# A change to a kernel

A Trainium2 kernel in raw Bass. Each change is traced through the code before it is run; then its result is given, and at the end why.

## The inputs

From the reference program:

~~~python
D_MODEL = 1024
BATCH = 1
SEQ = 256
DEPTH = 1
CHUNK = 128
N_SGU_GROUPS = 8
SGU_WIDTH = D_MODEL
SGU_GROUP_DIM = SGU_WIDTH // N_SGU_GROUPS
N_HEADS = 8
HEAD_DIM = 128
ATTN_WIDTH = N_HEADS * HEAD_DIM
Q_BLOCK = 128
D_FF = -(-8 * D_MODEL // (3 * 256)) * 256
EPS = 1e-6
_IN_SIZES = (SGU_WIDTH, SGU_WIDTH, ATTN_WIDTH, ATTN_WIDTH, ATTN_WIDTH, D_MODEL, D_MODEL, N_HEADS)
IN_WIDTH = sum(_IN_SIZES)
IN_SPLITS = tuple(int(s) for s in np.cumsum(_IN_SIZES)[:-1])
GRID_W = 64
N_MEM = 256
HEAD_DIM_2 = 64
MIX_WIDTH = D_MODEL
POOL_WIDTH = MIX_WIDTH // 4
POOL_WINDOWS = (2, 4, 8, 16)
POOL_GROUP = POOL_WIDTH // len(POOL_WINDOWS)
MLSTM_WIDTH = MIX_WIDTH // 4
MLSTM_HEADS = MLSTM_WIDTH // HEAD_DIM_2
MLSTM_CHUNK = 128
MLSTM_CONV = 5
ATTN_Q_WIDTH = MIX_WIDTH // 2
ATTN_Q_HEADS = ATTN_Q_WIDTH // HEAD_DIM_2
ATTN_KV_HEADS = ATTN_Q_HEADS // 4
ATTN_KV_WIDTH = ATTN_KV_HEADS * HEAD_DIM_2
ROPE_THETA = 10000.0
IN_COLS = sum(IN_SPLITS_2)
CA_HEADS = 4
N_EXPERTS = 16
def setup_inputs(seed=0):
    out = dict(first_inputs(seed))
    for name, value in second_inputs(seed + 1).items():
        if name != "x":
            out[name + "_2"] = value
    return out
def setup_inputs(seed=0):
    import zlib
    import numpy as np
    out = dict(_drawn_inputs(seed))
    spreads = {}
    factors = {'norm_mix_g_2': 2.904,
     'pool_scale_2': 4.181,
     'mlstm_norm_g_2': 6.765,
     'q_norm_g_2': 8.0,
     'k_norm_g_2': 8.0,
     'norm_mem_g_2': 8.0,
     'norm_ffn_g_2': 3.372}
    for name, (base, spread) in spreads.items():
        noise = np.random.default_rng([zlib.crc32(name.encode()), seed]).standard_normal(out[name].shape)
        drawn = base * np.exp(spread * noise) if base else spread * noise
        out[name] = jnp.asarray(drawn.astype(out[name].dtype))
    for name, factor in factors.items():
        out[name] = (out[name] * factor).astype(out[name].dtype)
    return out
~~~

## The kernel

This version passes the check below. Parts that the changes do not touch are left out, as marked.

~~~python
from contextlib import ExitStack
import numpy as np
import concourse.bass as bass
from concourse import mybir
F32 = mybir.dt.float32
F32R = mybir.dt.float32r
ALU = mybir.AluOpType
ACT = mybir.ActivationFunctionType
AX = mybir.AxisListType
P = 128
TOK, D = 256, 1024
TT = TOK // P
KT = D // P
NC = 512
# ... lines 15 to 26 left out
NE, CAP, EFF = 16, 32, 2048
# ... lines 28 to 35 left out
BODY = 2
# ... lines 37 to 92 left out
def build(nc, A, out):
    ctx = ExitStack()
    with ctx:
# ... lines 96 to 98 left out
        def sig(name):
            if name not in sems:
                sems[name] = ctx.enter_context(nc.semaphore(name))
            return sems[name]
# ... lines 103 to 119 left out
        with ExitStack() as parts:
            for region, width, dt in (("ring", SLOTS * SLOT, F32), ("split", 4 * HALF, F32R), ("big", 3 * TT * D, F32R),
# ... lines 122 to 126 left out
                as_f32r[region] = parts.enter_context(nc.sbuf_tensor(f"{region}_r", [P, width], dt))
# ... lines 128 to 133 left out
        round_r, c_pair, m_pair = (as_f32r[region] for region in ("round", "c_pair", "m_pair"))
# ... lines 135 to 156 left out
        def R(name, w=P, parts=P, off=0):
            return round_r[0:parts, RCOL[name] + off:RCOL[name] + off + w]
        ident = C("ident")
# ... lines 160 to 252 left out
        psB = ctx.enter_context(nc.psum_tensor("psB", [P, 4, NC], F32))
# ... lines 254 to 263 left out
        def add(name, parts, halves=None):
# ... lines 265 to 278 left out
        def add_cols(name, w, c0, n=NC, halves=None):
# ... lines 280 to 379 left out
        def _(sp):
            sp.dma_start(ident, A["consts"][:, 0:P]).then_inc(sig("ident_vecs_loaded"), 16)
# ... lines 382 to 407 left out
            def expert_load(n, e=None):
# ... lines 409 to 422 left out
                if s is None:
                    for i, count, dst in SPREAD:
                        c0, c1 = int(i * NC), int((i + count) * NC)
                        sp.dma_start(dst, src[:, c0:c1]).then_inc(expert_signal(n, True), 16)
# ... lines 427 to 441 left out
            sp.wait_ge(*lo_signal(pieces["wo"][-1][0]))
# ... lines 443 to 446 left out
            sp.wait_ge(sig("piece_used"), pieces["wo"][0][0] + 1)
            expert_load(8)
            after_slot(sp, "wo")
# ... lines 450 to 471 left out
        def _(pe):
# ... lines 473 to 546 left out
            def feat_major_wide(ps, name, tag=None):
                for b in range(2):
# ... lines 549 to 555 left out
                    for f in range(2):
# ... lines 557 to 560 left out
                        if tag and b == 0 and f == 0:
                            for i, x_ready in enumerate(("xh_ready", "xl_ready")):
                                for k in range(KT):
                                    pe.wait_ge(sig(x_ready), SPLIT_TURNS.index(tag) * 4 + k // 2 + 1)
                                    pe.matmul(dst[:, i * TOK:(i + 1) * TOK], hi[:, k, fs], HTS[i][:, k, :],
                                              start=(i == 0 and k == 0), stop=False, skip_group_check=True)
                        else:
                            for k in range(KT):
                                pe.matmul(dst, hi[:, k, fs], HTW[:, k, :], start=(k == 0), stop=False, skip_group_check=True)
                        if f == 0:
                            pe.wait_ge(*lo_signal(n))
                        for k in range(KT):
                            ins = pe.matmul(dst[:, 0:TOK], lo[:, k, fs], HTS[0][:, k, :], start=False, stop=(k == KT - 1),
                                            skip_group_check=True)
                    ins.then_inc(sig("piece_used"), 1)
            def keep_warm(spare, n, src=None):
                for _ in range(n):
                    pe.matmul(spare, ident, C("le", spare.shape[1]) if src is None else src, start=True, stop=True)
            def gate_partials(first, n, ps, tag=None):
                for i, x_ready in enumerate(("xh_ready", "xl_ready")):
                    for k in range(KT):
# ... lines 582 to 584 left out
                        ins = pe.matmul(ps[c:c + 32, 0, 0:TOK], GATE_W[:, o:o + 32], HTS[i][:, k, :].bitcast(F32),
                                        start=(i == 0 and k < 4), stop=(i == 1 and k >= 4), skip_group_check=True)
                return ins
            def transposes(tag, src, made=None, tiles=range(KT)):
                for t in range(TT):
# ... lines 590 to 595 left out
                    for k in tiles:
                        ins = pe.transpose(psB[:, k // 2, (k % 2) * TOK + t * P:(k % 2) * TOK + (t + 1) * P],
                                           src[:, t, k * P:(k + 1) * P], ident)
                        if t == TT - 1 and k % 2 == 1:
                            ins.then_inc(sig("turned"), 1)
            def turn_tile(tag, ps, t, x_ready):
                for k in range(KT):
                    pe.wait_ge(sig(x_ready), 2 * t + k // (KT // 2) + 1)
                    ins = pe.transpose(ps[:, k // 2, (k % 2) * TOK + t * P:(k % 2) * TOK + (t + 1) * P],
                                       X[:, t, k * P:(k + 1) * P], ident)
                    if k % 2 == 1 and t == 1:
                        ins.then_inc(sig("turned"), 1)
            def warm_up(n):
                for _ in range(n):
                    pe.matmul(psA[:, 1, 0:TOK], c_pair[:, 0:P], c_pair[:, :], start=True, stop=True)
# ... lines 611 to 613 left out
            pe.transpose(psA[:, 0, 0:NROW], VROWS, C("ident", NROW, NROW)).then_inc(sig("cols_tr"), 1)
# ... lines 615 to 651 left out
            def scores1(grp):
                for b in range(4):
# ... lines 654 to 656 left out
                        pe.wait_ge(sig("consts_rounded"), 1)
                        pe.wait_ge(sig("c_ready"), 1)
                        pe.wait_ge(sig("k_ready"), 1)
                        pe.wait_ge(sig("q_ready"), 1)
                    else:
                        pe.wait_ge(sig("p1_exp"), 4)
                        pe.wait_ge(sig("k_ready"), 2)
                    for t in range(TT):
# ... lines 665 to 672 stand in the diff
                if grp == 1:
                    pe.wait_ge(sig("pt1_ready"), 1)
                    pe.wait_ge(sig("yb_ready"), 1)
                for b in range(4):
                    h = 4 * grp + b
                    for j in range(3):
                        ins = pe.transpose(psB[:, b, j * P:(j + 1) * P], PB[:, h, j * P:(j + 1) * P], ident)
                ins.then_inc(sig("pt1_tr"), 1)
# ... lines 681 to 766 left out
            upper = [(0, 2, le2[:, hi_t]), (1, 2, C("le")), (1, 3, ler2[:, hi_t]), (0, 3, C("le_rev")), (1, 0, ident), (0, 1, C("anti"))]
            both = [(0, 2, le2, slice(0, TOK)), (1, 3, ler2, slice(0, TOK)), (1, 2, C("le"), hi_t), (0, 3, C("le_rev"), hi_t)]
            lower = [(0, 2, le2[:, lo_t]), (1, 3, ler2[:, lo_t]), (0, 0, ident), (1, 1, C("anti"))]
            for i in range(6):
                if i < 4:
                    t, c, m, cs = both[i]
                    pe.matmul(psB[0:8, 2, cs], GPv[:, t, c, :], m, start=(i == 0), stop=(i == 3), skip_group_check=True)
                    t, c, m = lower[i]
                    pe.matmul(psB[32:40, 0, lo_t], GPv[:, t, c, :], m, start=(i == 0), stop=(i == 3), skip_group_check=True)
                t, c, m = upper[i]
                ins = pe.matmul(psB[64:72, 0, hi_t], GPv[:, t, c, :], m, start=(i == 0), stop=(i == 5), skip_group_check=True)
# ... lines 778 to 780 left out
            for t in range(TT):
                ins = pe.transpose(psB[:, 0, t * P:(t + 1) * P], ROWS4[:, t * P:(t + 1) * P], ident)
            ins.then_inc(sig("tk8_tr"), 1)
            tok_major_split(0, "mvo", rows=(1,))
            def ml_products(pair):
# ... lines 786 to 793 left out
                ins.then_inc(sig("ml_mm"), 1)
            def ml_masks(h):
                ps = ML_SPREAD[h % 2]
                if h >= 2:
                    pe.wait_ge(sig("ex_ready"), 2 * (h - 1))
                for d, mask in enumerate(("neg_lt", "neg_gt")):
                    r = M_PAIR[d]
                    sel = R("sel", P, P, (4 * d + h) * P)
# ... lines 802 to 811 stand in the diff
                for d in range(2):
                    base = d * 130
                    a = AM[h % 2][:, d, :]
                    if d == 0:
                        parts = [(0, [(0, 0)]), (1, [(P, 0), (TOK, 1)])]
                    else:
                        parts = [(0, [(0, 0), (P, 1)]), (1, [(TOK, 1)])]
                    for t, terms in parts:
                        for i, (c0, s) in enumerate(terms):
                            ins = pe.matmul(products[:, base + t * 65:base + (t + 1) * 65], a[:, c0:c0 + P],
# ... lines 822 to 838 left out
            for b in range(2):
                for part in range(2):
                    cs = slice(part * TOK, (part + 1) * TOK)
                    for j, x, w, _ in passes("akvup", b, HTS, count=(part == 0)):
                        for t in range(TT):
                            for k in range(h):
                                ins = pe.matmul(psA[:, 2 + part, t * TOK:(t + 1) * TOK], x[:, b * h + k, t * P:(t + 1) * P], w[:, k, cs],
                                                start=(b == 0 and j == 0 and t == 0 and k == 0), stop=(b == 1 and j == 2 and k == h - 1),
                                                skip_group_check=True)
# ... lines 848 to 853 left out
            for i in range(4):
                for t in range(TT):
                    ins = pe.transpose(psB[:, i // 2, (i % 2) * TOK + t * P:(i % 2) * TOK + (t + 1) * P], RQ[:, t, i, :], ident)
# ... lines 857 to 860 left out
            for i in range(2):
                for s in range(TT):
                    for b in range(2):
                        g = 2 * i + b
                        ins = pe.matmul(psA[64 * b:64 * b + 64, 0, i * TOK:(i + 1) * TOK], UP[:, s, g * 64:(g + 1) * 64], band[:, g, s, :],
                                        start=(s == 0), stop=(s == 1), skip_group_check=True)
            ins.then_inc(sig("pool_mm"), 1)
            pe.wait_ge(sig("rope_ready"), 3)
            for t in range(TT):
                ins = pe.transpose(psB[:, 2, t * P:(t + 1) * P], RQ[:, t, 4, :], ident)
# ... lines 871 to 886 left out
            def at_turn(i):
# ... lines 888 to 891 left out
                for g in range(AT_KV):
                    pe.wait_ge(sig("p2_ready"), 2 * i + g + 1)
                    for t in range(TT):
                        for k in range(2):
                            ins = pe.transpose(psB[:, 2 + g, k * TOK + t * P:k * TOK + (t + 1) * P],
                                               P2[:, 2 * (i % 2) + g, t, k * P:(k + 1) * P], ident)
                    ins.then_inc(sig("pt2_tr"), 1)
            def at_values(i):
                pe.wait_ge(sig("pt2_ready"), 2 * i + 2)
                for k in range(2):
                    for g in range(AT_KV):
                        ins = pe.matmul(psB[64 * g:64 * g + 64, 2, 0:TOK], AV[:, k, g * 64:(g + 1) * 64], PT2[:, g, k, :],
                                        start=(k == 0), stop=(k == 1), skip_group_check=True)
# ... lines 905 to 967 left out
            for t in range(TT):
                for i in range(2):
                    ins = pe.transpose(psB[:, 0, i * TOK + t * P:i * TOK + (t + 1) * P], YM[:, t, i * P:(i + 1) * P], ident)
# ... lines 971 to 974 left out
            def turn_last(t, ks):
                for k in ks:
                    ins = pe.transpose(turned_last(t, k // 2)[:, (k % 2) * P:(k % 2 + 1) * P], X[:, t, k * P:(k + 1) * P], ident)
                    if k % 2 == 1:
                        ins.then_inc(sig("turned"), 1)
            def residual_sum(c, t, half):
                sl = slice(half * TOK, (half + 1) * TOK)
                return pe.matmul(psA[:, 2 * c + t, sl], ident, X[:, t, c * NC + sl.start:c * NC + sl.stop], start=(half == 0), stop=(half == 1),
                                 skip_group_check=True)
# ... lines 984 to 996 left out
            def ca_turn(h):
# ... lines 998 to 1000 left out
                for t in range(TT):
                    for k in range(2):
                        ins = pe.transpose(psA[:, 2 + h % 2, k * TOK + t * P:k * TOK + (t + 1) * P],
                                           P3[:, h, t, k * P:(k + 1) * P], ident)
# ... lines 1005 to 1013 left out
            def ca_out(h):
                n = pieces["wo"][h // 2][0]
                w_hi, w_lo = ((W_HI, W_LO)[i][n % 2].rearrange("p (k n) -> p k n", k=2) for i in range(2))
                if h % 2 == 0:
                    if h == 0:
                        assert where["wo"] == used[0]
# ... lines 1020 to 1064 left out
            for k in range(KT):
                wait_h("n5", k, 1)
                j = k % 4
                ins = pe.matmul(psB[32 * j:32 * j + 32, 0, 0:TOK], WR[:, k, :], HT5[:, k, :],
                                start=(k < 4), stop=(k >= 4), skip_group_check=True)
# ... lines 1070 to 1079 left out
            for t in range(TT):
                ins = pe.transpose(psB[0:NE, 1, t * P:(t + 1) * P], AFF[:, t, :], ident)
# ... lines 1082 to 1088 left out
            for t in range(TT):
                ins = pe.transpose(psB[:, 2, t * NE:(t + 1) * NE], TKW[:, t * P:(t + 1) * P], C("ident", NE, NE))
# ... lines 1091 to 1096 left out
            def gather(c0, bank=3, ks=range(KT)):
                for k in ks:
                    for t in range(TT):
                        ins = pe.matmul(psB[:, bank, TOK + k * CAP:TOK + (k + 1) * CAP], XN[:, t, k * P:(k + 1) * P],
                                        SEL[:, t, c0:c0 + CAP] if type(c0) is int else SEL[:, t, bass.ds(c0, CAP)], start=(t == 0), stop=(t == 1))
# ... lines 1102 to 1109 left out
            def expert_pair(e=None):
                for q in range(BODY):
# ... lines 1112 to 1124 left out
                    for k in range(GU_SLOTS):
# ... lines 1126 to 1139 left out
                        if k == 3:
# ... lines 1141 to 1143 left out
                            for t in range(TT):
                                ins = pe.matmul(psB[:, 3, t * P:(t + 1) * P], GSC[:, t, :, :].rearrange("p r n -> p (r n)"),
                                                ident, start=True, stop=True)
# ... lines 1147 to 1161 left out
                    for j in range(DN_SLOTS):
                        if end and 0 < j < DN_SLOTS - 1:
                            keep_warm(psB[:, 3, 0:TOK], j)
                        for c2 in range(2):
# ... lines 1166 to 1169 left out
                            for n in range(2):
                                for r in range(2):
                                    c = 2 * c2 + r
                                    g = 2 * n + r
                                    if w[2 * c + n] is None:
                                        for h in range(2):
                                            ins = pe.matmul(psB[32 * g:32 * g + 32, 2, h * TOK:(h + 1) * TOK],
                                                            HTE[:, c, 32 * j:32 * j + 32], SPREAD[h - 2][2],
                                                            start=False, stop=False, skip_group_check=True)
                                        continue
                                    ins = pe.matmul(psB[32 * g:32 * g + 32, 2, :], HTE[:, c, 32 * j:32 * j + 32], w[2 * c + n],
                                                    start=(j == 0 and c2 == 0), stop=(j == DN_SLOTS - 1 and c2 == 1),
                                                    skip_group_check=True)
                        ins.then_inc(sig("slot_used"), 1)
                    pe.wait_ge(sig("e_dn"), pair_count(e, BODY, q + 1))
                    for n, t in LAST_SUMS:
                        pe.matmul(psA[:, 2 * n + t, :], GC[64 * n:64 * n + 64, t, :], DN[64 * n:64 * n + 64, :],
                                  start=False, stop=True, skip_group_check=True).then_inc(sig("sums"), 1)
# ... lines 1188 to 1192 left out
        def _(act):
# ... lines 1194 to 1200 left out
            def stream_square(x_ready, i, junk):
                t, c0, n = ((0, 0, D), (1, 0, NC), (1, NC, NC))[i]
                act.wait_ge(sig(x_ready), i + 2)
                a.activation(junk[i], X[:, t, c0:c0 + n], ACT.Square, accum_out=SS[:, i:i + 1]).then_inc(sig("squares"), 1)
            def split_hi(name, b=None):
                for n, view in pieces[name] if b is None else pieces[name][b:b + 1]:
                    i = where[name]
                    act.wait_ge(loaded_sem(i), loaded_no(i))
                    if n >= 2:
                        act.wait_ge(sig("piece_used"), n - 1)
                    a.copy(W_HI[n % 2].rearrange("p (k n) -> p k n", k=view.shape[1]), view).then_inc(sig("hi_ready"), 1)
# ... lines 1212 to 1223 left out
            a.activation(junkA[:, 0:1], c_pair[:, 0:1].bitcast(F32), ACT.Square)
# ... lines 1225 to 1230 left out
            split_hi("vs0", 1)
# ... lines 1232 to 1239 left out
            split_hi("vs1")
            act.wait_ge(sig("root_ready"), 1)
            from_pair(0, "vs", VS, ACT.Gelu_apprx_tanh, "vs_gelu")
            split_hi("u0")
# ... lines 1244 to 1246 left out
            a.copy(R("ident"), ident).then_inc(sig("consts_rounded"), 1)
# ... lines 1248 to 1252 left out
            split_hi("u1")
            from_pair(0, "u", YA, ACT.Gelu_apprx_tanh, "u_gelu")
            split_hi("ga0")
            from_pair(1, "u", YA, ACT.Gelu_apprx_tanh, "u_gelu")
            split_hi("ga1")
            from_pair(0, "ga", SG, ACT.Sigmoid, "ga_sig")
            split_hi("q0")
# ... lines 1260 to 1263 left out
            split_hi("q1", 0)
            part_of("q", 0, QT)
            split_hi("q1", 1)
            split_hi("k0", 0)
            part_of("q", 1, QT)
            split_hi("k0", 1)
            split_hi("k1", 0)
            part_of("k", 0, KTt)
            split_hi("k1", 1)
            split_hi("va0", 0)
            part_of("k", 1, KTt)
            split_hi("va0", 1)
# ... lines 1276 to 1288 left out
            split_hi("va1")
            exp1(1)
            split_hi("gb0")
            turned1(0)
            split_hi("gb1")
            act.wait_ge(sig("yag_ready"), 2)
            from_pair(0, "gb", SG, ACT.Sigmoid, "gb_sig")
            split_hi("wout0", 0)
# ... lines 1297 to 1300 left out
            split_hi("wout0", 1)
            operand_hi("mg", banks=(2, 3))
            split_hi("wout1")
# ... lines 1304 to 1310 left out
            split_hi("gu0", 0)
            post_squares(1)
            split_hi("gu0", 1)
# ... lines 1314 to 1323 left out
            for c in range(N_GU):
# ... lines 1325 to 1329 left out
                split_hi(f"gu{c + 1}" if c + 1 < N_GU else "down0", 0)
# ... lines 1331 to 1336 left out
                split_hi(f"gu{c + 1}" if c + 1 < N_GU else "down0", 1)
            for i in range(4, FFT, 4):
                split_hi(f"down{i // 4}")
# ... lines 1340 to 1345 left out
            split_hi("mqk")
# ... lines 1347 to 1365 left out
            split_hi("mvo", 0)
            taps(1)
            split_hi("mvo", 1)
# ... lines 1369 to 1371 left out
            split_hi("aq", 0)
# ... lines 1373 to 1383 left out
            def ml_exp(h):
                ps = ML_SPREAD[h % 2]
                for d in range(2):
                    act.wait_ge(sig("ml_mm"), 5 * (h // 2) + (d + 1, d + 4)[h % 2])
                    if h >= 2:
                        act.wait_ge(sig("am_ready"), 2 * (h - 2) + d + 1)
                    for s in range(TT):
                        c0, n = ((0, TOK), (TOK, P))[s] if d == 0 else ((0, P), (P, TOK))[s]
                        col = (2 * d + s) * 8 + 4 * d + h
                        ins = a.activation(EX[h % 2][:, d, c0:c0 + n], ps[:, d, c0:c0 + n], ACT.Exp, bias=TK8[:, col:col + 1])
# ... lines 1394 to 1396 left out
            split_hi("aq", 1)
            split_hi("akvup", 0)
# ... lines 1399 to 1401 left out
            for t in range(TT):
# ... lines 1403 to 1405 left out
                if t == 0:
                    split_hi("akvup", 1)
            act.wait_ge(sig("mvo_ready"), 1)
            a.activation(OG, OG, ACT.Sigmoid).then_inc(sig("mvo_ready"), 1)
            split_hi("w2b", 0)
# ... lines 1411 to 1449 left out
            split_hi("w2b", 1)
# ... lines 1451 to 1463 left out
            split_hi("wq", 0)
# ... lines 1465 to 1467 left out
            split_hi("wq", 1)
# ... lines 1469 to 1485 left out
            def ca_out(h):
                act.wait_ge(sig("pv3_mm"), h + 1)
                a.copy(OCS[0][:, h, :], psA[:, h % 2, 0:TOK]).then_inc(sig("oc_ready"), 1)
            ca_queries(0)
            ca_queries(1)
            split_hi("wo", 0)
            ca_exp(0)
            ca_queries(2)
            ca_exp(1)
            ca_queries(3)
            ca_turned(0)
            ca_exp(2)
            ca_turned(1)
            ca_out(0)
            ca_exp(3)
            ca_turned(2)
            ca_out(1)
            split_hi("wo", 1)
            ca_turned(3)
            ca_out(2)
            ca_out(3)
            stream_square("x4_ready", 0, SQ5)
            tile_copies("n5", 0, HT5)
            stream_square("x4_ready", 1, SQ5)
            tile_copies("n5", 1, HT5)
            stream_square("x4_ready", 2, SQ5)
            act.wait_ge(sig("lg_ready"), 2)
            for t in range(TT):
                ins = a.activation(AFF[:, t, :], psB[:, 2, t * NE:(t + 1) * NE], ACT.Exp, bias=T_a[:, t:t + 1], scale=RR[:, t:t + 1],
# ... lines 1515 to 1538 left out
        def _(pool):
# ... lines 1540 to 1551 left out
            pool.dma_start(gain[:, 0:D], A["sgu_norm_g"].to_broadcast([P, D])).then_inc(sig("gain_loaded"), 16)
# ... lines 1553 to 1555 left out
            pool.dma_start(gain2, A["mix_post_g"].to_broadcast([P, D])).then_inc(sig("gain_loaded"), 16)
            pool.dma_start(brow, A["rows"].to_broadcast([P, NBROW])).then_inc(sig("small_loaded"), 16)
# ... lines 1558 to 1561 left out
            pool.dma_start(gain[:, 0:D], A["ffn_post_g"].to_broadcast([P, D])).then_inc(sig("gain_loaded"), 16)
# ... lines 1563 to 1568 left out
            def split_lo(name, b=None):
                for n, view in pieces[name] if b is None else pieces[name][b:b + 1]:
                    shape = dict(k=view.shape[1])
                    pool.wait_ge(sig("hi_ready"), n + 1)
                    nc.gpsimd.tensor_tensor(W_LO[n % 2].rearrange("p (k n) -> p k n", **shape), view,
                                            W_HI[n % 2].bitcast(F32).rearrange("p (k n) -> p k n", **shape), ALU.subtract).then_inc(lo_signal(n)[0], 1)
            root("post2")
            root("n3")
            split_lo("mqk")
            pool.wait_ge(sig("aq_gained"), 1)
            pr = QK[:, 1, 0:AT_H, :].rearrange("p h (n two) -> p h n two", two=2)
            cs = [C(nm, 32, P, 32).rearrange("p (a n) -> p a n", a=1).to_broadcast([P, AT_H, 32]) for nm in ("cos", "sin")]
# ... lines 1581 to 1586 left out
            for i in range(2):
                for g in range(AT_KV):
                    o = RQ[:, 1, 0:4, 64 * g:64 * g + 64].rearrange("p i (n two) -> p i n two", two=2)[:, :, :, i]
                    a, b = (turned[2 * i + j][:, 4 * g:4 * g + 4, :] for j in range(2))
                    ins = nc.gpsimd.tensor_tensor(o, a, b, (ALU.subtract, ALU.add)[i])
# ... lines 1592 to 1596 left out
            pool.dma_start(gain[:, 0:D], A["final_norm_g_2"].rearrange("(a n) -> a n", a=1).to_broadcast([P, D])).then_inc(sig("gain_loaded"), 16)
# ... lines 1598 to 1600 left out
        def _(dve):
            v = nc.vector
            chain = [0]
            def link(ins):
                chain[0] += 1
                ins.then_inc(sig("dve_chain"), 1)
                dve.wait_ge(sig("dve_chain"), chain[0])
# ... lines 1608 to 1610 left out
            def norm_rows(tag):
                link(v.tensor_tensor_reduce(XN[:, 1, :], X[:, 1, :], X[:, 1, :], 1.0, 0.0, ALU.mult, ALU.add, SS[:, 1:2]))
                dve.wait_ge(sig("squares"), NORMS.index(tag) + 1)
                root(v.tensor_scalar(VV[:, 0:2], SS[:, 0:2], 1.0 / D, EPS, ALU.mult, ALU.add), tag)
                for t in range(TT):
                    v.tensor_scalar(XN[:, t, :], X[:, t, :], RR[:, t:t + 1], None, ALU.mult).then_inc(sig("rows_normed"), 1)
            def split_lo(name, b=None):
                for n, view in pieces[name] if b is None else pieces[name][b:b + 1]:
                    shape = dict(k=view.shape[1])
                    dve.wait_ge(sig("hi_ready"), n + 1)
                    v.tensor_tensor(W_LO[n % 2].rearrange("p (k n) -> p k n", **shape), view,
                                    W_HI[n % 2].bitcast(F32).rearrange("p (k n) -> p k n", **shape), ALU.subtract).then_inc(sig("lo_ready"), 1)
# ... lines 1623 to 1633 left out
            def post_norm(n, ps, g, halves, loaded, done_name):
# ... lines 1635 to 1640 left out
                link(v.tensor_tensor(VV[:, 0:2], SS[:, 0:2], SS[:, 2:4], ALU.add))
                root(v.tensor_scalar(VV[:, 0:2], VV[:, 0:2], 1.0 / D, EPS, ALU.mult, ALU.add), f"post{n}")
                for t in range(TT):
                    ins = v.scalar_tensor_tensor(X[:, t, :], XN[:, t, :], RR[:, t:t + 1], X[:, t, :], ALU.mult, ALU.add)
                ins.then_inc(sig(done_name), 1)
                dve.wait_ge(sig(done_name), 1)
            v.memset(c_pair[:, :].bitcast(F32), 0.0).then_inc(sig("pair_zeroed"), 1)
# ... lines 1648 to 1657 left out
            split_lo("vs0", 0)
            operand_lo("n1", ROW["mix_pre_g"], banks=(2, 3))
            split_lo("vs0", 1)
            dve.wait_ge(sig("squares"), 1)
            v.tensor_scalar(VV[:, 0:2], SS[:, 0:2], 1.0 / D, EPS, ALU.mult, ALU.add).then_inc(sig("mean_ready"), 1)
            dve.wait_ge(sig("root_ready"), 1)
            for t in range(TT):
                v.tensor_scalar(DG[:, t, :], ident, R1[:, t:t + 1], None, ALU.mult).then_inc(sig("rows_normed"), 1)
            split_lo("vs1")
            dve.wait_ge(sig("consts_loaded"), 16 * 2)
            v.tensor_tensor(WT, WS,
                            C("le").rearrange("p (a t) -> p a t", a=1).to_broadcast([P, H1, P]), ALU.mult).then_inc(sig("wT_ready"), 1)
            split_lo("u0", 0)
            dve.wait_ge(sig("f_mm"), 1)
            v.tensor_copy(FT, psB[:, 0, 0:TOK]).then_inc(sig("f_copied"), 1)
            split_lo("u0", 1)
# ... lines 1674 to 1677 left out
            link(v.tensor_scalar(z, z, bf_col[:, 0:1], None, ALU.add))
# ... lines 1679 to 1687 left out
            root(v.tensor_scalar(VV[:, 0:2], MV[:, :, 1], EPS, None, ALU.add), "ln")
            split_lo("u1", 0)
# ... lines 1690 to 1693 left out
            split_lo("u1", 1)
# ... lines 1695 to 1698 left out
            link(v.tensor_tensor_scan(CN, z, z, 0.0, ALU.add, ALU.max))
            link(v.tensor_copy(c_pair[0:H1, :], CN))
            v.tensor_tensor(c_pair[LO_ROW:PAIR_ROWS, :], CN, c_pair[0:H1, :].bitcast(F32), ALU.subtract).then_inc(sig("c_ready"), 1)
            split_lo("ga0", 0)
            split_lo("ga0", 1)
            for t in range(TT):
                dve.wait_ge(sig("mix_mm"), t + 1)
                dve.wait_ge(sig("u_gelu"), 2)
                for g in range(H1):
                    r = ROW["b_spatial"] + g
                    ya = YA[:, t, g * P:(g + 1) * P]
                    ins = v.scalar_tensor_tensor(ya, psB[:, 2 * t + g // 4, (g % 4) * P:(g % 4 + 1) * P], cols[:, r:r + 1], ya,
                                                 ALU.add, ALU.mult)
                ins.then_inc(sig("ya_mix"), 1)
                split_lo("ga1", t)
            for c in range(2):
# ... lines 1715 to 1718 left out
                split_lo(f"q{c}")
            per_token = RB.rearrange("p (a n) -> p a n", a=1).to_broadcast([P, 4, TOK])
            for c in range(2):
                dve.wait_ge(sig("part_copied"), c + 1)
                q = QT[:, 4 * c:4 * c + 4, :]
                link(v.tensor_tensor(q, q, (psB, psA)[c][:, :, 0:TOK], ALU.add))
                v.scalar_tensor_tensor(q, q, P ** -0.5, per_token, ALU.mult, ALU.mult).then_inc(sig("q_ready"), 1)
                split_lo(f"k{c}")
            def copy_k(c):
                dve.wait_ge(sig("part_copied"), 2 + c + 1)
                keys = KTt[:, 4 * c:4 * c + 4, :]
                link(v.tensor_tensor(keys, keys, (psB, psA)[c][:, :, 0:TOK], ALU.add))
# ... lines 1731 to 1736 stand in the diff
            def copy_va(c):
                after_slot(dve, f"va{c}")
                for t in range(TT):
                    ins = v.tensor_scalar(VA[:, t, c * NC:(c + 1) * NC], psA[:, 2 * c + t, :], R1[:, t:t + 1], None, ALU.mult)
                ins.then_inc(sig("va_ready"), 1)
            def gated(grp):
                dve.wait_ge(sig("pv1_mm"), grp + 1)
                dve.wait_ge(sig("gb_sig"), grp + 1)
# ... lines 1745 to 1752 left out
                v.tensor_tensor(YA[:, :, sl], YA[:, :, sl], SG[:, :, sl], ALU.add).then_inc(sig("yb_ready"), 1)
            copy_k(0)
            split_lo("va0", 0)
            copy_k(1)
            split_lo("va0", 1)
            max1(0)
            split_lo("va1")
            copy_va(0)
            max1(1)
            split_lo("gb0")
# ... lines 1763 to 1765 left out
            split_lo("gb1")
            gated(0)
            split_lo("wout0", 0)
            operand_lo("mg", banks=(0, 1))
            gated(1)
            split_lo("wout0", 1)
            operand_lo("mg", banks=(2, 3))
            split_lo("wout1")
            split_lo("gu0", 0)
            post_norm(1, psA, gain2, ("wout0", "wout1"), 2, "x1_ready")
            norm_rows("n2")
            split_lo("gu0", 1)
            operand_lo("n2", ROW["ffn_pre_g"])
            for c in range(N_GU):
                ps, hid = (psA, psB)[c % 2], SIL[:, c % 2, :, :]
                dve.wait_ge(sig("silu_ready"), 3 * c + 1)
                v.tensor_tensor(hid, hid, ps[:, 0:2, 0:TOK], ALU.add).then_inc(sig("gate_summed"), 1)
                split_lo(f"gu{c + 1}" if c + 1 < N_GU else "down0", 0)
                dve.wait_ge(sig("silu_ready"), 3 * c + 3)
                link(v.tensor_tensor(UPS, UPS, ps[:, 2:4, 0:TOK], ALU.add))
# ... lines 1786 to 1789 left out
                split_lo(f"gu{c + 1}" if c + 1 < N_GU else "down0", 1)
            for i in range(4, FFT, 4):
                split_lo(f"down{i // 4}")
# ... lines 1793 to 1797 left out
            v.tensor_tensor(w, w, g.rearrange("p (k a) -> p k a", a=1).to_broadcast([P, KT, NE]), ALU.mult).then_inc(sig("wr_ready"), 1)
# ... lines 1799 to 1804 left out
            link(v.tensor_tensor(gz, psB[:, 1, 0:32].rearrange("p (t h) -> p t h", t=TT),
                                 gb_bc.rearrange("p (a h) -> p a h", a=1).to_broadcast([P, TT, 16]), ALU.add))
# ... lines 1807 to 1815 left out
            def conv(b):
                dve.wait_ge(sig("first_tap"), b + 1)
                for j in range(1, CONV):
                    for c in (2 * b, 2 * b + 1):
                        r = ROW["mlstm_conv_w_2"] + j * 4 + c
                        ins = v.scalar_tensor_tensor(QM[:, c, :], CQ[:, c, j:j + TOK], cols[:, r:r + 1], QM[:, c, :], ALU.mult, ALU.add)
# ... lines 1822 to 1825 left out
            split_lo("mvo", 0)
# ... lines 1827 to 1837 left out
            split_lo("mvo", 1)
# ... lines 1839 to 1842 left out
            split_lo("aq", 0)
            def ml_decay(h):
                products = ML_PRODUCT[h % 2]
                dve.wait_ge(sig("ml_mm"), 5 * (h // 2) + 3)
                for d in range(2):
# ... lines 1848 to 1854 left out
                    for c0, s0, n in pieces:
                        ins = v.scalar_tensor_tensor(AM[h % 2][:, d, c0:c0 + n], products[:, s0:s0 + n], ML_D ** -0.5,
                                                     EX[h % 2][:, d, c0:c0 + n], ALU.mult, ALU.mult)
# ... lines 1858 to 1863 left out
            split_lo("aq", 1)
# ... lines 1865 to 1868 left out
            split_lo("akvup", 0)
            ml_keep(2)
            ml_keep(3)
            def rope(pr, even, odd, cs, RTv):
                for par, outs in enumerate((even, odd)):
                    v.tensor_tensor(RTv[0], pr[0], cs[par], ALU.mult)
                    link(v.tensor_tensor(RTv[1], pr[1], cs[1 - par], ALU.mult))
                    op = ALU.subtract if par == 0 else ALU.add
                    for o, sel in outs:
                        ins = v.tensor_tensor(o, sel(RTv[0]), sel(RTv[1]), op)
# ... lines 1879 to 1881 left out
            for t in (1, 0):
                if t == 0:
                    dve.wait_ge(sig("q2_squares"), 1)
                v.tensor_tensor(QK[:, t, 0:AT_H, :], psA[:, t, :].rearrange("p (h d) -> p h d", d=AT_D),
                                qg_bc.rearrange("p (a d) -> p a d", a=1).to_broadcast([P, AT_H, AT_D]), ALU.mult).then_inc(sig("aq_gained"), 1)
            split_lo("akvup", 1)
            for t in range(TT):
                dve.wait_ge(sig("q2_squares"), t + 1)
                ins = v.tensor_reduce(VV[:, 10 * t:10 * t + AT_H], RQ[:, t, 0:4, :].rearrange("p i (g d) -> p (i g) d", d=AT_D), AX.X, ALU.add)
            ins.then_inc(sig("aq_ready"), 1)
            dve.wait_ge(sig("aq_ready"), 1)
            v.tensor_scalar(VV_T[:, :, 0:AT_H], VV_T[:, :, 0:AT_H], 1.0 / AT_D, EPS, ALU.mult, ALU.add).then_inc(sig("mean_ready"), 1)
            dve.wait_ge(sig("aq_gained"), 2)
            pr = QK[:, 0, 0:AT_H, :].rearrange("p h (n two) -> p h n two", two=2)
            cs = [C(nm, 32).rearrange("p (a n) -> p a n", a=1).to_broadcast([P, AT_H, 32]) for nm in ("cos", "sin")]
# ... lines 1897 to 1900 left out
            for t in range(TT):
                ins = v.tensor_tensor(KK[:, t, :, :], KK[:, t, :, :],
                                      kg_bc.rearrange("p (a d) -> p a d", a=1).to_broadcast([P, AT_KV, AT_D]), ALU.mult)
# ... lines 1904 to 1907 left out
            for t in range(TT):
                ins = v.tensor_reduce(VV[:, 10 * t + AT_H:10 * t + 10], RQ[:, t, 4, :].rearrange("p (g d) -> p g d", d=AT_D), AX.X, ALU.add)
            link(ins)
            v.tensor_scalar(VV_T[:, :, AT_H:10], VV_T[:, :, AT_H:10], 1.0 / AT_D, EPS, ALU.mult, ALU.add).then_inc(sig("mean_ready"), 1)
            for t in range(TT):
                pr = KK[:, t, :, :].rearrange("p h (n two) -> p h n two", two=2)
                cs = [C(nm, 32, P, 32 * t).rearrange("p (a n) -> p a n", a=1).to_broadcast([P, AT_KV, 32]) for nm in ("cos", "sin")]
# ... lines 1915 to 1920 left out
            for t in range(TT):
                ks = RQ[:, t, 4, :].rearrange("p (h d) -> p h d", d=AT_D)
                ins = v.tensor_tensor(ks, ks, RS[:, 10 * t + 8:10 * t + 10].rearrange("p (h a) -> p h a", a=1).to_broadcast([P, AT_KV, AT_D]), ALU.mult)
# ... lines 1924 to 1943 left out
            def ml_out(step):
# ... lines 1945 to 1954 left out
                elif step == 1:
                    link(v.tensor_tensor(OM16[:, :, 0:64], OM16[:, :, 0:64],
                                         RR[:, 0:16].rearrange("p (a o) -> p a o", o=1).to_broadcast([P, 16, 64]), ALU.mult))
                elif step == 2:
                    for t in range(TT):
                        ins = v.tensor_tensor(YM[:, t, :].rearrange("p (h d) -> p h d", d=64), OM[:, :, 0, t, 0:64], OM[:, :, 1, t, 0:64], ALU.add)
                    link(ins)
                    link(v.tensor_tensor(sq, ey, ey, ALU.mult))
                elif step == 3:
                    link(v.tensor_reduce(MLV[:, 0:8], sq, AX.X, ALU.add))
                    v.tensor_scalar(MLV[:, 0:8], MLV[:, 0:8], 1.0 / ML_D, EPS, ALU.mult, ALU.add).then_inc(sig("mean_ready"), 1)
                elif step == 4:
                    dve.wait_ge(sig("root_ready"), list(ROOTS).index("ml") + 1)
                    link(v.tensor_tensor(ey, ey, RR[:, 0:8].rearrange("p (a o) -> p a o", o=1).to_broadcast([P, 8, 64]), ALU.mult))
                    dve.wait_ge(sig("mvo_ready"), 2)
                    link(v.tensor_tensor(YM, YM, OG, ALU.mult))
                    v.tensor_tensor(YM, YM, mg_bc.rearrange("p (a n) -> p a n", a=1).to_broadcast([P, TT, 256]), ALU.mult).then_inc(sig("ym_ready"), 1)
# ... lines 1972 to 1974 left out
            split_lo("w2b", 0)
            for i in range(AT_H // 2):
                if i == 2:
                    split_lo("w2b", 1)
# ... lines 1979 to 1990 left out
            split_lo("wq", 0)
# ... lines 1992 to 1996 left out
            def residual_mean(tag):
                dve.wait_ge(sig("squares"), 3 + 3 * (tag == "n5") + 3)
                link(v.tensor_tensor(SS[:, 1:2], SS[:, 1:2], SS[:, 2:3], ALU.add))
                v.tensor_scalar(VV[:, 0:2], SS[:, 0:2], 1.0 / D, EPS, ALU.mult, ALU.add).then_inc(sig("mean_ready"), 1)
# ... lines 2001 to 2003 left out
            for t in range(TT):
                for c in range(2):
# ... lines 2006 to 2010 left out
                    v.tensor_tensor(X[:, t, sl], X[:, t, sl], psA[:, 2 * c + t, :], ALU.add).then_inc(sig("x3_ready"), 1)
# ... lines 2012 to 2014 left out
            split_lo("wq", 1)
# ... lines 2016 to 2019 left out
                over_sum("p3", h, h + 1, P3[:, h])
            def ca_rest(h):
                dve.wait_ge(sig("oc_ready"), h + 1)
                v.tensor_tensor(OCS[1][:, h, :], psA[:, h % 2, 0:TOK], OCS[0][:, h, :].bitcast(F32), ALU.subtract).then_inc(sig("ol_ready"), 1)
            ca_max(0)
            ca_norm(0)
            ca_max(1)
            split_lo("wo", 0)
            ca_norm(1)
            ca_max(2)
            ca_max(3)
            ca_norm(2)
            ca_rest(0)
            ca_norm(3)
            ca_rest(1)
            split_lo("wo", 1)
            ca_rest(2)
            ca_rest(3)
            for t in range(TT):
                for c in range(2):
                    if 2 * t + c < 3:
                        dve.wait_ge(sig("tile_mm"), 3 + 2 * t + c + 1)
                    else:
                        after_slot(dve, "wo")
                    sl = slice(c * NC, (c + 1) * NC)
                    v.tensor_tensor(X[:, t, sl], X[:, t, sl], psB[:, 2 * c + t, :], ALU.add).then_inc(sig("x4_ready"), 1)
# ... lines 2046 to 2056 left out
            v.tensor_tensor(AFF, AFF, T_a[:, 4:6].rearrange("p (t a) -> p t a", a=1).to_broadcast([P, TT, NE]), ALU.mult).then_inc(sig("lg_ready"), 1)
# ... lines 2058 to 2071 left out
            def select(t0, t1, e0, e1):
                n = (t1 - t0) * (e1 - e0)
                se = SEL[:, t0:t1, e0 * CAP:e1 * CAP].rearrange("p t (e s) -> p (t e) s", s=CAP)
                return v.tensor_tensor(se, POST[:, t0:t1, e0:e1].rearrange("p t (e a) -> p (t e) a", a=1).to_broadcast([P, n, CAP]),
                                       C("iota", CAP).rearrange("p (a s) -> p a s", a=1).to_broadcast([P, n, CAP]), ALU.is_equal)
            select(0, TT, 0, 1).then_inc(sig("sel_ready"), 1)
            ffn_g = cols[:, ROW["norm_ffn_g_2"]:ROW["norm_ffn_g_2"] + KT].rearrange("p (k a) -> p k a", a=1)
            def next_tokens(count, bank=3, ks=slice(0, KT)):
                dve.wait_ge(sig("e_gathered"), count)
                n = ks.stop - ks.start
                return v.tensor_tensor(XC[:, ks, :], psB[:, bank, TOK + ks.start * CAP:TOK + ks.stop * CAP].rearrange("p (k n) -> p k n", k=n),
                                       ffn_g[:, ks, :].to_broadcast([P, n, CAP]), ALU.mult)
# ... lines 2084 to 2089 left out
            for t in range(TT):
                se = SEL[:, t, 0:NE * CAP].rearrange("p (e s) -> p e s", s=CAP)
                ge = GS[:, t, :].rearrange("p (e s) -> p e s", s=CAP)
                link(v.tensor_tensor(ge, se, AFF[:, t, :].rearrange("p (e a) -> p e a", a=1).to_broadcast([P, NE, CAP]), ALU.mult))
            def expert_pair(e=None):
                for q in range(BODY):
                    c0 = pair_count(e, BODY * CAP, q * CAP)
                    for t in range(TT):
                        gs = GS[:, t, c0:c0 + CAP] if e is None else GS[:, t, bass.ds(c0, CAP)]
                        ins = v.tensor_copy(GSC[:, t, :, :], gs.rearrange("p (a s) -> p a s", a=1).to_broadcast([P, 4, CAP]))
# ... lines 2100 to 2115 left out
            for i, (c, t) in enumerate(LAST_SUMS):
                dve.wait_ge(sig("post_squares"), 8 + i + 1)
                if c == 1:
                    link(v.tensor_tensor(VV[:, t:t + 1], SS[:, i - 1:i], SS[:, i:i + 1], ALU.add))
                    v.tensor_scalar(VV[:, t:t + 1], VV[:, t:t + 1], 1.0 / D, EPS, ALU.mult, ALU.add).then_inc(sig("mean_ready"), 1)
# ... lines 2121 to 2153 left out
~~~

## The check

Each version is built for the chip and then run in the instruction-level simulator with its race detector on. The run must end, and the outputs must be finite and agree with the reference within bounds. A version can fail by a data race, a semaphore race, a deadlock, NaN or inf, wrong values, a read of memory that it has not written, or a refusal by the build. The simulator fills memory that was never written with NaN and refuses most reads of bytes that still belong to an earlier tile.

## Change 1, to the kernel above

~~~diff
--- before.py
+++ after.py
@@ -665,8 +665,7 @@
                         n = (t + 1) * P
                         o = t * P
                         pe.matmul(psB[:, b, o:o + n], QT[:, h, t * P:(t + 1) * P], KTt[:, h, 0:n], start=True, stop=False)
-                        pe.matmul(psB[:, b, o:o + n], R("sel", P, P, h * P), c_pair[:, 0:n], start=False, stop=False)
-                        ins = pe.matmul(psB[:, b, o + t * P:o + n], R("ident"), R("neg_gt"), start=False, stop=True)
+                        ins = pe.matmul(psB[:, b, o:o + n], R("sel", P, P, h * P), c_pair[:, 0:n], start=False, stop=True)
                 ins.then_inc(sig("s1_mm"), 1)
             def turn1(grp):
                 pe.wait_ge(sig("p1_exp"), 8)
@@ -802,10 +801,10 @@
                     o = ps[:, d, :]
                     for s in range(TT):
                         c0, j0, n = ((0, 0, TOK), (TOK, P, P))[s] if d == 0 else ((0, 0, P), (P, 0, TOK))[s]
-                        diag = c0 + s * P - j0
-                        pe.matmul(o[:, c0:c0 + n], sel, r[:, j0:j0 + n], start=True, stop=False)
-                        ins = pe.matmul(o[:, diag:diag + P], R("ident"), R(mask), start=False, stop=True)
-                    ins.then_inc(sig("ml_mm"), 1)
+                        pe.matmul(o[:, c0:c0 + n], sel, r[:, j0:j0 + n], start=(s == 0), stop=False, skip_group_check=True)
+                    pe.matmul(o.rearrange("p (a n) -> p a n", n=TOK)[:, :, 0:P], R("ident"),
+                              R(mask).rearrange("p (a n) -> p a n", a=1).to_broadcast([P, 2, P]),
+                              start=False, stop=True, skip_group_check=True).then_inc(sig("ml_mm"), 1)
             def ml_values(h):
                 products = ML_PRODUCT[h % 2]
                 pe.wait_ge(sig("am_ready"), 2 * h + 2)
@@ -1731,6 +1730,11 @@
                 v.tensor_tensor(keys, keys, per_token, ALU.mult).then_inc(sig("k_ready"), 1)
             def max1(grp):
                 dve.wait_ge(sig("s1_mm"), grp + 1)
+                mask = R("neg_gt").bitcast(F32).rearrange("p (a n) -> p a n", a=1).to_broadcast([P, 4, P])
+                for t in range(TT):
+                    diagonal = psB[:, :, 2 * t * P:(2 * t + 1) * P]
+                    ins = v.tensor_tensor(diagonal, diagonal, mask, ALU.add)
+                link(ins)
                 for t in range(TT):
                     ins = v.tensor_reduce(NM[:, 8 * t + 4 * grp:8 * t + 4 * grp + 4], psB[:, :, t * P:t * P + (t + 1) * P], AX.X, ALU.max, negate=True)
                 ins.then_inc(sig("nm1_ready"), 1)
~~~

### Trace

1. Hunks in order.
   - `scores1`: the `R("ident")` x `R("neg_gt")` matmul goes, and the `sel` x `c_pair` matmul becomes the last of its group (`stop=True`) and carries `s1_mm`. Touches psB, 4 banks.
   - `ml_masks`: the `sel` x `r` matmul gets `start=(s == 0)`. One strided mask matmul per d replaces two, and it carries `ml_mm`. Touches `ML_SPREAD[h % 2]`.
   - `max1`: two in-place DVE adds of `neg_gt` on psB plus one `link`, before the reduces.

2. Do the DVE adds cover exactly the columns the removed matmul covered? Old columns were `o + t*P : o+n`, with `o = t*P` and `n = (t+1)*P`. At t=0 this is 0:128. At t=1, o=128 and n=256, so 256:384. The new slice `2 * t * P:(2 * t + 1) * P` gives 0:128 and 256:384, for all four banks at once. The reduces read 0:128 and 128:384, so both diagonals lie inside what is reduced.

3. Is the added value the same? `ident.T @ neg_gt` is `neg_gt` itself, row by row. The DVE adds the same rounded words, seen as fp32, once per bank through a broadcast over dim 1. The order of summation (QK, then sel·c, then mask) is also unchanged. Masking moves engines without changing the result beyond rounding.

4. Is the PE group in `scores1` still well formed? For each b and t, QK has `start=True, stop=False` and then sel has `start=False, stop=True` on the same columns. The t=1 start clears the bank's bits, but the t=0 group is already finished and its data is kept. The Trainium skill says first_mm clears bits and not data. Columns 128:384 never overlap 0:128, so the group is sound.

5. Does `s1_mm` still mean that all eight groups are done? `ins` is the last sel matmul at b=3, t=1, and the increment sits after both loops, once per call. Matmuls complete in program order, as the Trainium skill states for TensorE. `dve.wait_ge(sig("s1_mm"), grp + 1)` therefore gates the new read-modify-write: value 1 for group 0 and 2 for group 1.

6. DVE now reads `R("neg_gt")`; who orders that read after the rounding? No direct wait on `consts_rounded` appears in `max1`. In group 0, PE passes `pe.wait_ge(sig("consts_rounded"), 1)` before its matmuls, and `s1_mm` follows them. DVE is thus ordered after the ACT copies through PE. PE itself read `neg_gt` behind that same single wait, so value 1 covers those bytes. A later overwrite is not indicated: `ml_masks` still uses the same name and contents much later.

7. DVE legality: each add has one PSUM input (`diagonal`) and one SBUF input, with an fp32 PSUM output. That respects the one-PSUM-input limit and the 4-byte write rule. In-place use is elementwise at identical addresses. The shapes are [P,4,128] on both inputs and the output.

8. Read after write on the same engine: the reduces read what the adds wrote, and the skill warns that DVE order alone does not protect this. `link(ins)` attaches the increment to the second add and waits for it. The first add is earlier on the same strict-FIFO engine, so the reduces follow both.

9. Could ACT read or PE overwrite psB during the adds? ACT's exponent uses the negated maximum that `nm1_ready` announces, and that increment is on the last reduce, after the link. The body of `exp1` is left out, but it needs NM in any case. PE's next scores wait `p1_exp` 4 and the turn waits `p1_exp` 8; both come from ACT after `nm1_ready`. The adds lie between `s1_mm` and `nm1_ready`, the window in which DVE already read these banks, so no new pairing with PE or ACT appears.

10. `ml_masks` columns by hand.
    - d=0: s=0 writes 0:256, s=1 writes 256:384; old diag was 0 and 256+128-128 = 256.
    - d=1: s=0 writes 0:128, s=1 writes 128:384; old diag was 0 and 128+128-0 = 256.
    - The new output view, split by n=256 and cut to 0:128, gives 0:128 and 256:384 in both directions.

    The same mask serves both halves, as before.

11. Does the s=1 matmul, now `start=False`, add onto stale data? At s=0 the start matmul has M=128, so it clears the bits of the whole bank over all four quadrants and then sets only its own columns. The s=1 columns, 256:384 or 128:384, are disjoint from those, so their bits are clear and it overwrites. The mask matmul then finds bits set on 0:128 and 256:384 and adds. Could d=1's start hurt d=0? Each d needs 384 fp32 columns, so two cannot share a 512-column bank, and d=0 is complete before d=1 starts.

12. Is the strided matmul legal? The moving operand is [P,2,128] with a zero step in dim 1, 256 columns; the output has step 256, inside one bank, and both operands are f32r. The rearrange needs the width of `ps[:, d, :]` to be a multiple of 256. `ML_SPREAD` is defined in omitted lines; whole banks (NC=512) fit, a 384-wide view would not. The definition is not printed.

13. Is the stop flag, which covers only the diagonals, a problem? All matmuls of this group carry `skip_group_check=True`. `feat_major_wide` does likewise: it starts a 512-wide `dst` and stops on `dst[:, 0:TOK]`.

14. `ml_mm` counts: one increment per d before and one per d now, so `ml_exp`'s d+1 and d+4 waits still fit. The increment is on the last PE instruction of that d. The `ex_ready` wait for h>=2 is untouched.

15. Weighing: no fault was found. The riskiest new access is the DVE in-place write of psB with the unfenced-looking `neg_gt` read; `dve.wait_ge(sig("s1_mm"), grp + 1)` closes it before and `link(ins)` after. The remaining doubt is the unprinted width of `ML_SPREAD`. The version is expected to pass.

Verdict before the run: it passes the check (chance of passing: 90 in 100).

### Result

The version passed the check.

## Why change 1 passed

A near version produced NaN or inf:

~~~text
NonfiniteError: dt.float32@psA_set+1536:[[2048, 128], [1, 128]]_acted has 7262 nonfinite elements, 44.32373046875%
~~~

From that version to this one:

~~~diff
--- before.py
+++ after.py
@@ -802,5 +802,5 @@
                     for s in range(TT):
                         c0, j0, n = ((0, 0, TOK), (TOK, P, P))[s] if d == 0 else ((0, 0, P), (P, 0, TOK))[s]
-                        pe.matmul(o[:, c0:c0 + n], sel, r[:, j0:j0 + n], start=True, stop=False, skip_group_check=True)
+                        pe.matmul(o[:, c0:c0 + n], sel, r[:, j0:j0 + n], start=(s == 0), stop=False, skip_group_check=True)
                     pe.matmul(o.rearrange("p (a n) -> p a n", n=TOK)[:, :, 0:P], R("ident"),
                               R(mask).rearrange("p (a n) -> p a n", a=1).to_broadcast([P, 2, P]),
@@ -1494,5 +1494,4 @@
             ca_queries(3)
             ca_turned(0)
-            split_hi("wo", 1)
             ca_exp(2)
             ca_turned(1)
@@ -1501,4 +1500,5 @@
             ca_turned(2)
             ca_out(1)
+            split_hi("wo", 1)
             ca_turned(3)
             ca_out(2)
@@ -2033,9 +2033,9 @@
             ca_max(2)
             ca_max(3)
-            split_lo("wo", 1)
             ca_norm(2)
             ca_rest(0)
             ca_norm(3)
             ca_rest(1)
+            split_lo("wo", 1)
             ca_rest(2)
             ca_rest(3)
~~~

The easiest place to break is the `sel` matmul in `ml_masks`. The kernel before the change started every s, but each mask matmul followed its own start at once. After the change both `sel` matmuls come first and one mask matmul follows, so a second start would land in between.

The Trainium skill gives the deciding rule: a start clears the has_written bits of the whole 2 KiB bank over the written quadrants, and a matmul without start overwrites where the bit is clear. With `start=True` at both s, the s=1 start clears the bits of columns 0:128, already written at s=0. The mask matmul then replaces the `sel` term there instead of adding. Columns 256:384, written at s=1, still add. This holds for both d.

`start=(s == 0)` prevents it: one clear, then s=1 overwrites disjoint columns whose bits are clear, and the mask adds on both diagonals.

The near version's message fits. Offset 1536 in a row of 2048 is bank 3, column 0, and the window is 128 wide, which matches `ml_exp` at d=1, s=0. Of its 128 x 128 = 16384 elements, 7262 are nonfinite (44.3 %), likely the unmasked triangle, where the exponent lacks its `sel` term and overflows. That `ML_SPREAD` lies there is inferred from the address. The other lines that differ only move `split_hi("wo", 1)` and `split_lo("wo", 1)`, which write `W_HI` and `W_LO` and not psA. The pass settles nothing about the chip.

The trace in hindsight. Step 11 decided it: the start at s=0 clears the bank, s=1 overwrites clear bits, and the mask adds. 

Step 8 claims that the reduces follow the first add: the `link` waits on the second add, and the first add is earlier on the same strict-FIFO engine. The skill's measured stale reads went away with one intervening DVE op, and the second add is one.

Step 12 left the width of `ML_SPREAD` open. The clean build settles that the rearrange is accepted, and the near message points to bank 3 of psA. Step 9 rested on the left-out body of `exp1`; the pass shows no race there in the simulator.

To carry over. When several matmuls that start groups in the same quadrants of one PSUM bank are gathered ahead of a shared accumulating matmul, check that only the first one starts, because each later start clears the bits of columns already written there.
